# A change to a kernel

A Trainium2 kernel in raw Bass. Each change is traced through the code before it is run; then its result is given, and at the end why.

## The inputs

From the reference program:

~~~python
D_MODEL = 1024
BATCH = 1
SEQ = 256
DEPTH = 1
GRID_W = 64
HEAD_DIM = 64
NA_HEADS = 8
NA_KH_MAX = 8
NA_KW = 16
NA_WIDTH = NA_HEADS * HEAD_DIM
SWA_Q_HEADS = 8
SWA_KV_HEADS = 2
SWA_WINDOW = 128
SWA_BLOCK = 128
SWA_Q_WIDTH = SWA_Q_HEADS * HEAD_DIM
SWA_KV_WIDTH = SWA_KV_HEADS * HEAD_DIM
ROPE_THETA = 500000.0
ROPE_DIM = HEAD_DIM // 4
D_FF = 4 * D_MODEL
IN_WIDTH = 3 * NA_WIDTH + SWA_Q_WIDTH + 2 * SWA_KV_WIDTH + 2 * D_MODEL
IN_SPLITS = [
    NA_WIDTH,
    2 * NA_WIDTH,
    3 * NA_WIDTH,
    3 * NA_WIDTH + SWA_Q_WIDTH,
    3 * NA_WIDTH + SWA_Q_WIDTH + SWA_KV_WIDTH,
    3 * NA_WIDTH + SWA_Q_WIDTH + 2 * SWA_KV_WIDTH,
    3 * NA_WIDTH + SWA_Q_WIDTH + 2 * SWA_KV_WIDTH + D_MODEL,
]
DEEPNORM_ALPHA = (2.0 * DEPTH) ** 0.25
DEEPNORM_BETA = (8.0 * DEPTH) ** -0.25
LN_EPS = 1e-5
MASK_VALUE = -1e30
DEPTH_2 = 2
N_A = DEPTH_2 // 2
N_B = DEPTH_2 - N_A
POOL_WINDOWS = (2, 4, 8, 16)
N_POOL_GROUPS = len(POOL_WINDOWS)
N_KV_HEADS = 4
WINDOW = 128
def setup_inputs(seed=0):
    out = dict(first_inputs(seed))
    for name, value in second_inputs(seed + 1).items():
        if name != "x":
            out[name + "_2"] = value
    return out
def setup_inputs(seed=0):
    import zlib
    import numpy as np
    out = dict(_drawn_inputs(seed))
    spreads = {}
    factors = {'b_in': 6.442,
     'na_rpb': 8.0,
     'swa_sink': 8.0,
     'w_branch_swa': 2.695,
     'b_ff1': 3.956,
     'sinks_2': 3.289,
     'ffn_conv_b_2': 3.724}
    for name, (base, spread) in spreads.items():
        noise = np.random.default_rng([zlib.crc32(name.encode()), seed]).standard_normal(out[name].shape)
        drawn = base * np.exp(spread * noise) if base else spread * noise
        out[name] = __import__('jax').numpy.asarray(drawn.astype(out[name].dtype))
    for name, factor in factors.items():
        out[name] = (out[name] * factor).astype(out[name].dtype)
    return out
~~~

## The kernel

This version passes the check below. Parts that the changes do not touch are left out, as marked.

~~~python
from contextlib import ExitStack
import numpy as np
import concourse.bass as bass
from concourse import mybir
F32 = mybir.dt.float32
F32R = mybir.dt.float32r
BF16 = mybir.dt.bfloat16
I32 = mybir.dt.int32
ALU = mybir.AluOpType
ACT = mybir.ActivationFunctionType
AX_X = mybir.AxisListType.X
P = 128
T = 256
TT = T // P
D = 1024
DC = D // P
HD = 64
# ... lines 18 to 25 left out
ALPHA = float(2.0 ** 0.25)
# ... lines 27 to 30 left out
POOL_WINDOWS = (2, 4, 8, 16)
BAND0 = P + POOL_WINDOWS[-1]
BAND_W = BAND0 + P
UNIT = 2048
UC = UNIT // DC
WIDE = UNIT // 2
RING = 3
U_QKV = 0
U_GATE = U_QKV + 9
U_VALUE = U_QKV + 4
U_BRANCH = U_GATE + 8
U_WOUT = U_BRANCH + 4
U_FF = U_WOUT + 4
PAIRS1 = F1 // (2 * P)
U_POOL = U_FF + 2 * PAIRS1
U_GLU0 = U_POOL + 1
PAIRS2 = F2 // (2 * P)
U_KV = U_GLU0 + 3 * PAIRS2
U_Q = U_KV + 2
U_WO = U_Q + 4
U_GLU1 = U_WO + 4
N_UNITS = U_GLU1 + 3 * PAIRS2
SWAPS = {U_BRANCH + 1: U_BRANCH + 2, U_BRANCH + 2: U_BRANCH + 1, U_FF + 2 * PAIRS1 - 4: U_FF + 2 * PAIRS1 - 3, U_FF + 2 * PAIRS1 - 3: U_FF + 2 * PAIRS1 - 4}
# ... lines 54 to 61 stand in the diff
    if j == PAIRS2 - 1:
        return base + 3 * j - 2, base + 3 * j - 1
# ... lines 64 to 74 left out
def output_tile_units():
    units = list(range(U_QKV, U_BRANCH))
# ... lines 77 to 83 stand in the diff
    return 2 <= j < PAIRS1 - 2
FF_JOINT = PAIRS1 - 4
FF_JOINT_UNITS = [U_FF + 2 * j - 1 for j in range(PAIRS1) if ff_joint(j)]
FF_LAST_UNITS = [U_FF + 2 * PAIRS1 - 5, U_FF + 2 * PAIRS1 - 4]
def reads_before(n):
    if n in FF_JOINT_UNITS:
        return UP_INDEX[n]
    if n in FF_LAST_UNITS:
        return UP_INDEX[FF_LAST_UNITS[0]]
    return max([UP_INDEX[m] + 1 for m in UP_INDEX if m < n and glu_kind(m) == glu_kind(n)], default=0)
GATES_PAUSE = (1, 8)
OUT_MOST = 2
LN1, LN2, MIXPRE0, MIXPOST0, FFNPRE0, FFNPOST0, MIXPRE1, MIXPOST1, FFNPRE1, FFNPOST1 = range(10)
# ... lines 97 to 102 stand in the diff
         (FFNPRE1, BOTH),
         (FFNPOST1, 0), (FFNPOST1, 1)]
ROOT = {root: i for i, root in enumerate(ROOTS)}
HALF = D // 2
# ... lines 107 to 110 left out
X_LN0, X_O1, X_MIXED, X_LN1, X_POOL, X_FFN0, X_KV, X_Q, X_O2, X_FFN1 = range(10)
# ... lines 112 to 125 left out
    at, out = 0, {}
# ... lines 127 to 137 left out
        self.eng, self.sem, self.n, self.offset = eng, sem, 0, 0
    def link(self, ins):
        ins.then_inc(self.sem, 1)
        self.n += 1
        self.eng.wait_ge(self.sem, self.n + self.offset)
# ... lines 143 to 156 left out
class Looped:
    def __init__(self, i, ups, pairs):
        self.i, self.ups, self.pairs = i, ups, pairs
# ... lines 160 to 163 left out
    def up(self, q):
# ... lines 165 to 167 left out
STRAIGHT = Straight()
GLU_ROUNDS = (PAIRS2 - 5) // 2
def build(nc, x, w_stream, params, consts, bands, rpb, positions, out):
    ctx = ExitStack()
    with ctx:
        def sb(name, shape, dt=F32):
            return ctx.enter_context(nc.sbuf_tensor(name, shape, dt))
        def sem(name):
            return ctx.enter_context(nc.semaphore(name))
# ... lines 177 to 180 left out
        x_hi = [x_both[s][:, :, 0, :] for s in range(2)]
        x_lo = [x_both[s][:, :, 1, :] for s in range(2)]
# ... lines 183 to 187 left out
        ident = sb("ident", [P, P])
# ... lines 189 to 191 left out
        neg_sink1 = sb("neg_sink1", [P, HEADS_SWA])
        neg_sink2 = sb("neg_sink2", [P, HEADS_2])
        ident_bf = sb("ident_bf", [P, P], BF16)
# ... lines 195 to 207 stand in the diff
        stat = sb("stat", [P, 11, 8])
        square_sums = sb("square_sums", [P, 10, TT * 4])
        moments6 = sb("moments6", [P, TT, 2 * 6])
# ... lines 211 to 236 left out
        xn_tok = gates[:, 8:16, :].rearrange("p (t c) n -> p t (c n)", t=TT)
        pos_i = probs[0][:, 0:T].bitcast(I32)
# ... lines 239 to 250 stand in the diff
        def hi_of(n):
            return far_hi[n] if n in far_hi else w_hi[n % RING][:, :]
        def lo_of(n):
            return far_lo[n] if n in far_lo else w_lo[n % RING][:, :]
        def wide(w, c):
            return w.rearrange("p (h c n) -> p h c n", h=2, c=4)[:, :, c % 4, :]
# ... lines 257 to 264 stand in the diff
            both = ups[:, (2, 0)[kind]:(2, 0)[kind] + 2, :]
            return both[:, :, 0:T], both[:, :, T:2 * T]
        na_bank = [down[0], down[1], up[2], up[0]]
# ... lines 268 to 274 left out
        w_hi_ready = sem("w_hi_ready")
        w_lo_ready = sem("w_lo_ready")
        unit_done = sem("unit_done")
        up_read = sem("up_read")
        x_hi_ready = sem("x_hi_ready")
        x_ready = sem("x_ready")
# ... lines 281 to 288 left out
        trig_ready = sem("trig_ready")
# ... lines 290 to 318 left out
        rstd_ready = sem("rstd_ready")
        rows_done = sem("rows_done")
        rows_ready = sem("rows_ready")
        band_landed = sem("band_landed")
# ... lines 323 to 328 stand in the diff
        s_ready = sem("s_ready")
# ... lines 330 to 347 left out
        kv_lo_ready = sem("kv_lo_ready")
# ... lines 349 to 361 left out
        def ccol(name, c=0, n=1):
            return con[:, CON[name] + c:CON[name] + c + n]
        def shifted(handle, width, offset):
            return bass.AP(handle[:, :].tensor, offset + P, [[width, P], [-P, 2], [1, T]])
        def pair_view(ap):
            return ap.rearrange("p (t n) -> p t n", t=2)
        def twice(ap):
            return ap.unsqueeze(1).to_broadcast([P, 2, T])
# ... lines 370 to 373 left out
        def hi_ready(fill, c):
            return hi_count[fill] + (c // 2 if fill == X_MIXED else c) + 1
# ... lines 376 to 392 left out
        def _(sp):
# ... lines 394 to 399 left out
            def load_bias(rr):
                at = GRID_ROWS - 3 - rr
                sp.dma_start(bias_na[rr * GRID_W:(rr + 1) * GRID_W, :, :],
# ... lines 403 to 409 stand in the diff
                        sp.dma_start(w32[n % RING][:, :].rearrange("p (h n) -> p h n", h=2),
                                     w_stream[at:at + 2, :, part:part + WIDE].rearrange("h p n -> p h n"))\
# ... lines 412 to 506 left out
                def product(at, j, j0):
                    pool.wait_ge(gelu_ready, at.pair(j + 1))
                    pool.wait_ge(conv_ready, at.pair(j + 1))
                    if j > j0:
                        pool.wait_ge(mid_ready, PAIRS1 + at.pair(j))
                    g.tensor_tensor(glu_m, glu_g, glu_c[1], ALU.mult).then_inc(mid_f32, 1)
# ... lines 513 to 530 left out
        def _(act):
# ... lines 532 to 541 left out
            def next_split(at, n):
                if n + RING < N_UNITS:
                    split(at, n + RING)
# ... lines 545 to 808 left out
            for c in range(DC):
                if c % 4 == 0:
                    act.wait_ge(x_turned, 4 * TURN[FFNPOST0] + c // 2 + 2)
                a.activation(x_hi[X_KV % 2][:, c, P:T], turned_token(c, 1), ACT.Copy, scale=pcol("kv_g", c))\
                    .then_inc(x_hi_ready, 1)
            for t in range(TT):
                for q in range(2):
                    act.wait_ge(x_new, 4 * POST.index(FFNPOST0) + 2 * t + q + 1)
                    mean_square(MIXPRE1, t, q, tok(res, t, q), pre_squared)
            for c in range(DC):
                if c % 4 == 0:
                    act.wait_ge(x_ready, DC * X_KV + c + 4)
                a.activation(pair_view(x_hi[X_Q % 2][:, c, :]), turned_tokens(c), ACT.Copy, scale=pcol("mix_pre1", c))\
                    .then_inc(x_hi_ready, 1)
            spans2 = [(0, P), (P, P + T)]
# ... lines 824 to 832 stand in the diff
                act.wait_ge(pt_done, g - 2)
                for t, (lo, hi) in enumerate(spans2):
                    ins = a.activation(probs[g % 3][:, lo:hi], down[h % 2][:, lo:hi], ACT.Exp,
# ... lines 836 to 838 left out
            def sinks2(p):
# ... lines 840 to 858 stand in the diff
            next_split(STRAIGHT, U_Q + 1)
            for p in range(8):
                probs_out(16 + 2 * p, P + T)
                if p + 1 < 8:
                    exps2(2 * p + 2)
# ... lines 864 to 871 stand in the diff
            for t in range(TT):
                for q in range(2):
                    act.wait_ge(*((wo_done, q + 1) if t == 0 else (unit_done, U_WO + q + 3)))
# ... lines 875 to 879 left out
            act.wait_ge(x_new, 4 * POST.index(FFNPOST1) + 4)
            act.dma_start(out[P:T, HALF + HALF // 2:D], res[:, 1, HALF + HALF // 2:D]).then_inc(out_stored, 16)
        @block.tensor
        def _(pe):
            m = nc.tensor.matmul
            def product(out_ap, w_cols, slot, xh, xl, first, last):
                m(out_ap, w_hi[slot][:, w_cols:w_cols + P], xl, start=first, stop=False, skip_group_check=True)
                m(out_ap, w_hi[slot][:, w_cols:w_cols + P], xh, start=False, stop=False, skip_group_check=True)
                return m(out_ap, w_lo[slot][:, w_cols:w_cols + P], xh, start=False, stop=last, skip_group_check=True)
# ... lines 889 to 892 left out
            def wide_product(out_ap, xh, xl, hi, lo, c):
                m(out_ap, xl, wide(hi, c), start=(c == 0), stop=False, skip_group_check=True)
                m(out_ap, xh, wide(hi, c), start=False, stop=False, skip_group_check=True)
                return m(out_ap, xh, wide(lo, c), start=False, stop=(c == DC - 1), skip_group_check=True)
            def tile(at, n, t, fill, chunks_from=None):
                s = n % RING
                if t == 0:
                    pe.wait_ge(w_lo_ready, at.unit(n + 1))
                    if reads_before(n):
                        pe.wait_ge(up_read, at.up(reads_before(n)))
                for c in range(DC):
                    if chunks_from is not None and t == 0:
                        pe.wait_ge(x_ready, chunks_from + c + 1)
                    ins = product(up[s][:, t * T:(t + 1) * T], c * UC + t * P, s, x_hi[fill % 2][:, c, :],
                                  x_lo[fill % 2][:, c, :], c == 0, c == DC - 1)
                if t == 1:
                    ins.then_inc(unit_done, 1)
            def first_unit(n, fill, low="with", ahead_of_low=None, second_halves=None):
                s = n % RING
                pe.wait_ge(*((w_lo_ready, n + 1) if low == "with" else (w_hi_ready, n + 1)))
                if reads_before(n):
                    pe.wait_ge(up_read, reads_before(n))
                def term(w, x, c, first, last):
                    for t in range(2):
                        ins = m(up[s][:, t * T:(t + 1) * T], w[:, c * UC + t * P:c * UC + (t + 1) * P], x[:, c, :],
                                start=(first and c == 0 and t == 0), stop=(last and c == DC - 1), skip_group_check=True)
                    return ins
                for c in range(DC):
                    if c % 2 == 0 or fill != X_MIXED:
                        pe.wait_ge(x_hi_ready, hi_ready(fill, c))
                    term(hi_of(n), x_hi[fill % 2], c, True, False)
                    if low == "with":
                        term(lo_of(n), x_hi[fill % 2], c, False, False)
                    if second_halves is not None and c == 1:
                        second_halves()
                if low == "second":
                    pe.wait_ge(w_lo_ready, n + 1)
                    for c in range(DC):
                        term(lo_of(n), x_hi[fill % 2], c, False, False)
                for c in range(DC):
                    pe.wait_ge(x_ready, DC * fill + c + 1)
                    ins = term(hi_of(n), x_lo[fill % 2], c, False, low != "last")
                if ahead_of_low is not None:
                    ahead_of_low()
                if low == "last":
                    pe.wait_ge(w_lo_ready, n + 1)
                    for c in range(DC):
                        ins = term(lo_of(n), x_hi[fill % 2], c, False, True)
                ins.then_inc(unit_done, 1)
# ... lines 942 to 1030 left out
            def last_sums_by_bank(n, pairs):
                for t in range(TT):
                    for q in range(2):
                        for k, (slot, ready) in enumerate(pairs):
# ... lines 1035 to 1041 left out
                            if (t, q) == (1, 1):
                                ins.then_inc(unit_done, 1)
                        if (t, q) != (1, 1):
                            ins.then_inc(down_done, 1)
            def sum_unit(at, n, j, slots, first):
                s = n % RING
                pe.wait_ge(w_lo_ready, at.unit(n + 1))
# ... lines 1049 to 1053 left out
                                                slice(c * D + q * HALF, c * D + (q + 1) * HALF), s,
                                                first and c == 0, False)
# ... lines 1056 to 1065 stand in the diff
                for _ in range(count):
                    m(bank[:, 0:P + T], ident_bf[:, :], mask2_bf[:, :], start=True, stop=True, skip_group_check=True)
# ... lines 1068 to 1070 left out
            def turn_half(source, t, q, last, whole=None):
                for c in range(4 * q, 4 * q + 4):
                    if whole is not None and c == 4 * q + 2:
                        pe.wait_ge(*whole)
# ... lines 1075 to 1261 left out
            pe.wait_ge(up_read, U_BRANCH)
# ... lines 1263 to 1266 left out
            def wout_tile(n, t):
                s, (part, q) = n % RING, divmod(n - U_WOUT, 2)
                pe.wait_ge(w_lo_ready, n + 1)
                for c in range(4 * part, 4 * part + 4):
                    pe.wait_ge(x_ready, DC * X_MIXED + c + 1)
# ... lines 1272 to 1277 stand in the diff
            for n in (U_WOUT + 2, U_WOUT + 3):
                wout_tile(n, 0).then_inc(wout_done, 1)
            for n in (U_WOUT + 2, U_WOUT + 3):
# ... lines 1281 to 1287 stand in the diff
                        turn_half(s_tok, t, q, False)
            pe.wait_ge(ln1_part, 1)
# ... lines 1290 to 1367 left out
            def glu(base, fill, k_pre, k_post):
                layer = (U_GLU0, U_GLU1).index(base)
                first_glu_units(base, fill, k_pre, k_post)
                def units(at, j):
# ... lines 1372 to 1389 left out
            def turn_token(t, q):
                pe.wait_ge(x_new, 4 * POST.index(FFNPOST0) + 2 * t + q + 1)
                for c in range(4 * q, 4 * q + 4):
                    ins = nc.tensor.transpose(turned_token(c, t), res[:, t, c * P:(c + 1) * P], ident[:, :])
                    if t and c % 2:
# ... lines 1395 to 1443 stand in the diff
                else:
# ... lines 1445 to 1450 left out
                for half in range(2):
                    m(down[half][:, 0:P + T], ident_bf[:, :], mask2_bf[:, :], start=False, stop=True,
                      skip_group_check=True).then_inc(s_done, 1)
            def attend2(h):
                def v(half, kc):
                    kv = 2 * (h // 8) + half
                    return v_tok2[:, kc, kv * HD:(kv + 1) * HD]
                attend_pair(16 + h, h // 2, X_O2, v, causal_attend)
# ... lines 1459 to 1465 stand in the diff
                if t == 1 and c % 4 == 3:
                    ins.then_inc(unit_done, 1)
# ... lines 1468 to 1470 left out
            OUT_SECOND = {2: (0, 1), 3: (0, 2), 4: (0, 3), 5: (0, 4), 6: (0, 5), 7: (0, 6)}
# ... lines 1472 to 1516 stand in the diff
                for q in range(2):
# ... lines 1518 to 1522 left out
        def _(dve):
            v = nc.vector
            chain = Chain(dve, dve_chain)
            def split(at, n):
                s = n % RING
                dve.wait_ge(w_hi_ready, at.unit(n + 1))
                v.tensor_tensor(lo_of(n), w32[s][:, :], hi_of(n).bitcast(F32), ALU.subtract).then_inc(w_lo_ready, 1)
            def next_split(at, n):
                if n + RING < N_UNITS:
                    split(at, n + RING)
# ... lines 1533 to 1584 left out
            def rotate(r, bank, tiles, count, cos, sin):
                dve.wait_ge(rot_done, r)
                src = bank[:, 0:count * T].rearrange("p (t n) -> p t n", t=count)
                t_ = tmp_rot[r % 2][:, 0:count, :]
                v.tensor_tensor(t_, src, sin.unsqueeze(1).to_broadcast([P, count, T]), ALU.mult).then_inc(rot_read, 1)
                chain.link(v.tensor_tensor(proj[:, tiles:tiles + count, :], proj[:, tiles:tiles + count, :],
                                           cos.unsqueeze(1).to_broadcast([P, count, T]), ALU.mult))
                dve.wait_ge(rot_read, r)
                v.tensor_tensor(proj[:, tiles:tiles + count, :], proj[:, tiles:tiles + count, :], t_, ALU.add)\
                    .then_inc(rot_ready, 1)
# ... lines 1595 to 1600 left out
            for n in range(U_QKV, U_GATE - 1):
# ... lines 1602 to 1606 left out
                if n == U_QKV + 1:
                    dve.wait_ge(vec_turned, 1)
                    v.tensor_copy(vec_rows[:, :], aux[:, 0:P]).then_inc(vec_copied, 1)
                if n == U_QKV + 2:
                    dve.wait_ge(const_ready, 1)
# ... lines 1612 to 1618 stand in the diff
                    rotate(1, down[0], 12, 2, ccol("cos1", 0, T), ccol("sin1", 0, T))
            def scores_out(h, bias, spans, neg_sink, width):
# ... lines 1621 to 1623 left out
                dst, src = scores[h % 2][:, 0:width], down[h % 2][:, 0:width]
                if width == 2 * T:
                    dst, src = pair_view(dst), pair_view(src)
# ... lines 1627 to 1640 left out
            def denominators(h, with_sink):
                dve.wait_ge(p_ready, h + 1)
                src = small[:, 1, 2 * h:2 * h + 2]
                if with_sink:
                    chain.link(v.tensor_tensor(small[:, 3, 2 * h:2 * h + 2], src, small[:, 2, 2 * h:2 * h + 2], ALU.add))
                    src = small[:, 3, 2 * h:2 * h + 2]
# ... lines 1647 to 1696 left out
            def mixed(half):
# ... lines 1698 to 1704 left out
                for gr in range(2 * half, 2 * half + 2):
                    dve.wait_ge(x_hi_ready, hi_count[X_MIXED] + gr + 1)
                    v.scalar_tensor_tensor(out=x_lo[X_MIXED % 2][:, 2 * gr:2 * gr + 2, :],
                                           in0=raw[:, 2 * gr:2 * gr + 2, :], scalar=0.5,
                                           in1=x_hi[X_MIXED % 2][:, 2 * gr:2 * gr + 2, :].bitcast(F32),
                                           op0=ALU.mult, op1=ALU.subtract).then_inc(x_ready, 2)
# ... lines 1711 to 1715 left out
            next_split(STRAIGHT, U_BRANCH + 2)
# ... lines 1717 to 1725 stand in the diff
                    out_, a_, b_ = stat[:, k, 0:TT], sums[:, :, 0], sums[:, :, 1]
                else:
                    out_, a_, b_ = stat[:, k, t:t + 1], sums[:, t, 0:1], sums[:, t, 1:2]
                dve.wait_ge(*count)
                v.scalar_tensor_tensor(out=out_, in0=a_, scalar=RMS_EPS, in1=b_, op0=ALU.add, op1=ALU.add)\
                    .then_inc(var_ready, 1)
            def lower(fills):
                for name, which in fills:
                    for c in range(DC):
                        dve.wait_ge(x_hi_ready, hi_count[which] + (c | 1) + 1)
# ... lines 1736 to 1798 left out
            def scale_pool_weights():
                dve.wait_ge(w_landed[U_POOL % RING], STRAIGHT.landed(U_POOL))
# ... lines 1801 to 1803 left out
                v.tensor_tensor(w, w, gain.to_broadcast([P, len(POOL_WINDOWS), 2, UC]), ALU.mult).then_inc(pool_w_scaled, 1)
            relu_square(STRAIGHT, 0)
# ... lines 1806 to 1811 stand in the diff
                    ff_units(at, j)
            ff_units(STRAIGHT, PAIRS1 - 3)
# ... lines 1814 to 1823 left out
            def scale_later_band():
                dve.wait_ge(rstd_ready, ROOT[MIXPRE0, 1] + 1)
                part = band_parts[:, :, BAND0:BAND_W]
# ... lines 1827 to 1899 left out
            def glu_pair(at, base, layer, j, k_pre):
                first = PAIRS2 * layer
                units = glu_ups(base, j)
                ends = j == PAIRS2 - 1
                for kind in range(2):
                    n = units[kind]
                    upper, u = glu_halves(kind)[0], glu_u[kind][:, :, 2:T + 2]
                    if joint(j):
                        dve.wait_ge(low_copied, FF_JOINT + 2 * at.pair(j) + kind - 1 + layer * JOINT_UNITS)
                        chain.link(v.tensor_tensor(u, upper, pair_view(probs[kind][:, :]), ALU.add))
# ... lines 1910 to 1916 stand in the diff
                        next_split(at, units[kind])
                    dve.wait_ge(conv_first, 2 * at.pair(first + j) + kind + 1)
                    dve.wait_ge(up_read, at.up(UP_INDEX[n] + 1))
# ... lines 1920 to 1960 left out
            for t in range(TT):
                for c in range(DC):
                    dve.wait_ge(*((x_hi_ready, hi_count[X_KV] + (c | 3) + 1) if t else (kv_hi_ready, (c | 3) + 1)))
                    v.scalar_tensor_tensor(out=x_lo[X_KV % 2][:, c, t * P:(t + 1) * P], in0=turned_token(c, t),
                                           scalar=pcol("kv_g", c), in1=x_hi[X_KV % 2][:, c, t * P:(t + 1) * P].bitcast(F32),
                                           op0=ALU.mult, op1=ALU.subtract).then_inc(x_ready if t else kv_lo_ready, 1)
            dve.wait_ge(w_lo_ready, U_GLU0 + 3 * PAIRS2 + 1)
            next_split(STRAIGHT, U_GLU0 + 3 * PAIRS2 - 2)
            variance(MIXPRE1, BOTH, (pre_squared, 4 * PRE.index(MIXPRE1) + 8))
            for c in range(DC):
                dve.wait_ge(x_hi_ready, hi_count[X_Q] + (c | 3) + 1)
                v.scalar_tensor_tensor(out=pair_view(x_lo[X_Q % 2][:, c, :]), in0=turned_tokens(c),
# ... lines 1973 to 1986 stand in the diff
                for t, (lo, hi) in enumerate(((0, P), (P, P + T))):
                    ins = v.tensor_reduce(small[:, 0, 2 * g + t:2 * g + t + 1], down[h % 2][:, lo:hi], AX_X, ALU.max,
                                          negate=True)
                chain.link(ins)
                v.tensor_scalar(small[:, 0, 2 * g:2 * g + 2], small[:, 0, 2 * g:2 * g + 2], SCALE, neg_sink2[:, h:h + 1],
                                ALU.mult, ALU.min).then_inc(negmax_ready, 1)
            def sinks2(p):
                g = 16 + 2 * p
                dve.wait_ge(negmax_ready, g + 2)
                v.tensor_tensor(small[:, 2, 2 * g:2 * g + 4].rearrange("p (h t) -> p h t", h=2),
                                small[:, 0, 2 * g:2 * g + 4].rearrange("p (h t) -> p h t", h=2),
                                pcol("sink2", 2 * p, 2).unsqueeze(2).to_broadcast([P, 2, 2]), ALU.add).then_inc(sink_added, 1)
            def totals(p):
                for h in (2 * p, 2 * p + 1):
                    if h == 2 * p:
# ... lines 2002 to 2008 stand in the diff
            next_split(STRAIGHT, U_Q)
            totals(0)
            for p in range(8):
                if p and p != BETWEEN_MAXIMA:
                    attention_out(X_O2, p - 1)
                if p + 1 < 8:
                    maxima(2 * p + 2)
                    if p == BETWEEN_MAXIMA:
# ... lines 2017 to 2030 stand in the diff
            mix_sums(MIXPOST1, wo_bank, row_b, 1, (row_b_landed, 32))
# ... lines 2032 to 2038 left out
def weight_stream(i):
# ... lines 2040 to 2053 left out
    units = list(columns(w_in))
    swa = i["w_branch_swa"][0][head_columns(SWA_ORDER)]
    for half in range(2):
# ... lines 2057 to 2075 left out
        rows = np.concatenate([i["ffn_conv_w_2"][layer], i["ffn_conv_b_2"][layer][None]])
# ... lines 2077 to 2098 left out
    half = HD // 8
# ... lines 2100 to 2106 left out
    table = {
        "na_mask": masked((ck >= start) & (ck < start + KW)),
        "swa_mask": masked(np.abs(j - p) <= 128),
        "mask2": masked((p - k2 >= 0) & (p - k2 < 128)),
        "cos1": np.cos(ang), "sin1": np.sin(ang) * np.where(d < half, -1.0, 1.0),
        "perm1": eye[partner1].T, "perm2": eye[partner2].T,
# ... lines 2113 to 2124 left out
    first = rpb.shape[1] // 2 - (GRID_ROWS - 1)
# ... lines 2126 to 2146 left out
~~~

## The check

Each version is built for the chip and then run in the instruction-level simulator with its race detector on. The run must end, and the outputs must be finite and agree with the reference within bounds. A version can fail by a data race, a semaphore race, a deadlock, NaN or inf, wrong values, a read of memory that it has not written, or a refusal by the build. The simulator fills memory that was never written with NaN and refuses most reads of bytes that still belong to an earlier tile.

## Change 1, to the kernel above

~~~diff
--- before.py
+++ after.py
@@ -54,8 +54,7 @@
 for _base in (U_GLU0, U_GLU1):
     _at = _base + 3 * (PAIRS2 - 2) + 1
     SWAPS.update({_at: _at + 1, _at + 1: _at + 2, _at + 2: _at})
-SWAPS.update({U_KV: U_KV + 1, U_KV + 1: U_KV})
-STREAM_BREAKS = ((U_BRANCH + 1, U_FF), (U_FF + 2 * PAIRS1 - 4, U_POOL), (U_GLU0 + 3 * PAIRS2 - 5, U_Q), (U_WO, U_GLU1), (U_GLU1 + 3 * PAIRS2 - 5, N_UNITS))
+STREAM_BREAKS = ((U_BRANCH + 1, U_FF), (U_FF + 2 * PAIRS1 - 4, U_POOL), (U_GLU0 + 3 * PAIRS2 - 5, U_GLU1), (U_GLU1 + 3 * PAIRS2 - 5, N_UNITS))
 def stream_unit(n):
     return SWAPS.get(n, n)
 def glu_ups(base, j):
@@ -77,7 +76,6 @@
     units += [U_FF] + [U_FF + 1 + 2 * j for j in range(PAIRS1 - 2)] + [U_FF + 2 * PAIRS1 - 4]
     for base in (U_GLU0, U_GLU1):
         units += [n for j in range(PAIRS2) for n in glu_ups(base, j)]
-    units += list(range(U_KV, U_WO))
     return sorted(units)
 UP_INDEX = {n: q for q, n in enumerate(output_tile_units())}
 def ff_joint(j):
@@ -97,6 +95,7 @@
 S_LN0 = 10
 POST = (MIXPOST0, FFNPOST0, MIXPOST1, FFNPOST1)
 PRE = (FFNPRE0, MIXPRE1, FFNPRE1)
+ROWS = (FFNPRE0, FFNPRE1)
 BOTH = TT
 ROOTS = [(LN1, 0), (LN1, 1), (LN2, 0), (MIXPRE0, 0), (LN2, 1), (MIXPRE0, 1), (MIXPOST0, 0), (MIXPOST0, 1),
          (FFNPRE0, BOTH), (FFNPOST0, 0), (FFNPOST0, 1), (MIXPRE1, BOTH), (MIXPOST1, 0), (MIXPOST1, 1),
@@ -195,13 +194,14 @@
         mask2_bf = sb("mask2_bf", [P, P + T], BF16)
         cos2 = sb("cos2", [P, T])
         sin2 = sb("sin2", [P, T])
+        turns2 = sb("turns2", [P, TT, 2, HD])
         res = sb("res", [P, TT, D])
         proj = sb("proj", [P, 18, T])
         raw = proj[:, 0:DC, :]
         s_tok = proj[:, 0:DC, :].rearrange("p (t c) n -> p t (c n)", t=TT)
         h_feat = proj[:, DC:2 * DC, :]
         pre_junk = [proj[:, c, :].bitcast(BF16) for c in (8, 9, 16, 17)]
-        rows = [sb(f"rows{s}", [P, T]) for s in range(2)]
+        rows = sb("rows", [P, T])
         vec_cols = sb("vec_cols", [P, P])
         vec_rows = sb("vec_rows", [P, P])
         vec_store = nc.dram_tensor("vec_store", (N_VECTORS * D,), F32, kind="Internal").ap()
@@ -239,12 +239,17 @@
         tmp_rot = [gates[:, 12:14, :], gates[:, 14:16, :]]
         angle = [scores[0][:, 0:T], scores[0][:, T:2 * T], scores[1][:, 0:T], scores[1][:, T:2 * T]]
         v_tok2 = v_tok[:, :, 0:4 * HD]
+        rotated = [proj[:, a:a + 2, :] for a in (2, 12, 14, 16, 12)]
         ups = ctx.enter_context(nc.psum_tensor("ups", [P, RING + 1, 2 * T], F32))
         up = [ups[:, b, :] for b in (0, 2, 3)]
         aux = ups[:, 1, :]
         downs = ctx.enter_context(nc.psum_tensor("downs", [P, 4, 2 * T], F32))
         down = [downs[:, b, :] for b in (0, 2, 1, 3)]
-        wo_bank = [[up[U_WO % RING], up[(U_WO + 1) % RING]], [aux, up[(U_WO + 2) % RING]]]
+        kv_bank = [ups[:, 2, :], ups[:, 3, :]]
+        query_bank = [ups[:, 0, :], ups[:, 1, :]]
+        wide_bank = [ups[:, 2, :], ups[:, 3, :]]
+        turned_bank = [down[0], down[1], ups[:, 0, :], ups[:, 1, :], ups[:, 0, :]]
+        wo_bank = [[ups[:, 2, :], ups[:, 1, :]], [ups[:, 3, :], ups[:, 0, :]]]
         far_hi = {U_WO + 2: x_both[X_Q % 2][:, 0:DC // 2, :, :].rearrange("p c s n -> p (c s n)")}
         far_lo = {U_WO + 2: x_both[X_Q % 2][:, DC // 2:DC, :, :].rearrange("p c s n -> p (c s n)")}
         slot_free = {U_WO + 2: U_WO, U_GLU1 + 1: U_WO}
@@ -257,8 +262,6 @@
         diff = [*up, aux]
         value_bank = [up[U_VALUE % RING], up[(U_VALUE + 1) % RING]]
         wout_bank = [[down[0], down[1]], [up[2], up[0]]]
-        def row_bank(k):
-            return aux if k == MIXPRE1 else down[0]
         def glu_bank(kind, t):
             return ups[:, (2, 0)[kind] + t, :]
         def glu_halves(kind):
@@ -323,6 +326,14 @@
         rot_done = sem("rot_done")
         rot_read = sem("rot_read")
         rot_ready = sem("rot_ready")
+        sin_signed = sem("sin_signed")
+        tables_turned = sem("tables_turned")
+        v2_ready = sem("v2_ready")
+        wide_done = sem("wide_done")
+        qk_read = sem("qk_read")
+        qk_rotated = sem("qk_rotated")
+        qk_turned = sem("qk_turned")
+        qk_ready = sem("qk_ready")
         v_turned = sem("v_turned")
         v_ready = sem("v_ready")
         s_done = sem("s_done")
@@ -403,7 +414,7 @@
                              rpb[:, :, at * GRID_W:(at + BIAS_ROWS) * GRID_W]).then_inc(bias_landed, 16)
             def load_unit(n):
                 sp.wait_ge(w_lo_ready, n - RING + 1)
-                for first, count in ((U_VALUE, 2), (U_WOUT, 4), (U_WO, 4)):
+                for first, count in ((U_VALUE, 2), (U_WOUT, 4), (U_KV, 2), (U_Q + 2, 2), (U_WO, 4)):
                     if first <= n < first + count:
                         tiles = count // 2
                         at, part = first + (n - first) % tiles * 2, (n - first) // tiles * WIDE
@@ -824,9 +835,9 @@
             ACT_SPLITS = {0: U_Q + 2, 2: U_Q + 3, 4: U_WO, 5: U_WO + 1, 6: U_WO + 2}
             def sink2(h):
                 return pcol("sink2", h)
-            def projected(n, tiles):
-                act.wait_ge(unit_done, n + 1)
-                a.activation(proj[:, tiles:tiles + 2, :], pair_view(up[n % RING][:, :]), ACT.Copy).then_inc(up_read, 1)
+            def turned_copy(i, tiles):
+                act.wait_ge(qk_turned, i + 1)
+                a.activation(proj[:, tiles:tiles + 2, :], pair_view(turned_bank[i][:, :]), ACT.Copy).then_inc(qk_ready, 1)
             def exps2(h):
                 g = 16 + h
                 act.wait_ge(negmax_ready, g + 1)
@@ -840,19 +851,18 @@
                 g = 16 + 2 * p
                 act.wait_ge(sink_added, p + 1)
                 a.activation(small[:, 2, 2 * g:2 * g + 4], small[:, 2, 2 * g:2 * g + 4], ACT.Exp).then_inc(sink_ready, 1)
-            act.wait_ge(unit_done, U_KV + 1)
+            next_split(STRAIGHT, U_KV - 1)
+            next_split(STRAIGHT, U_KV)
+            act.wait_ge(unit_done, U_KV + 2)
             act.wait_ge(rstd_ready, ROOT[MIXPRE1, BOTH] + 1)
             for kc in range(TT):
-                ins = a.activation(v_tok2[:, kc, :], up[U_KV % RING][:, kc * UC:(kc + 1) * UC], ACT.Copy,
+                ins = a.activation(v_tok2[:, kc, :], kv_bank[kc][:, UC:2 * UC], ACT.Copy,
                                    scale=stat[:, MIXPRE1, 2 + kc:3 + kc])
-            ins.then_inc(up_read, 1)
-            next_split(STRAIGHT, U_KV - 1)
-            next_split(STRAIGHT, U_KV)
-            projected(U_KV + 1, 0)
+            ins.then_inc(v2_ready, 1)
             next_split(STRAIGHT, U_KV + 1)
-            projected(U_Q, 4)
+            turned_copy(0, 0)
             next_split(STRAIGHT, U_Q)
-            projected(U_Q + 1, 6)
+            turned_copy(1, 4)
             exps2(0)
             exps2(1)
             sinks2(0)
@@ -864,8 +874,11 @@
                     exps2(2 * p + 3)
                     sinks2(p + 1)
                 probs_out(16 + 2 * p + 1, P + T)
-                if p < 2:
-                    projected(U_Q + 2 + p, 8 + 2 * p)
+                if p == 0:
+                    turned_copy(2, 6)
+                if p == 2:
+                    turned_copy(3, 8)
+                    turned_copy(4, 10)
                 if p in ACT_SPLITS:
                     next_split(STRAIGHT, ACT_SPLITS[p])
                 attention_out(16 + 2 * p + 1, X_O2, p)
@@ -1056,10 +1069,10 @@
                 ins.then_inc(unit_done, 1)
             def spread(k):
                 pe.wait_ge(rstd_ready, ROOT[k, BOTH] + 1)
-                if PRE.index(k):
-                    pe.wait_ge(rows_ready, PRE.index(k))
+                if ROWS.index(k):
+                    pe.wait_ge(rows_ready, ROWS.index(k))
                 for t in range(TT):
-                    ins = m(row_bank(k)[:, t * P:(t + 1) * P], stat[:, k, 2 + t:3 + t].to_broadcast([P, P]), ident[:, :],
+                    ins = m(down[0][:, t * P:(t + 1) * P], stat[:, k, 2 + t:3 + t].to_broadcast([P, P]), ident[:, :],
                             start=True, stop=True, skip_group_check=True)
                 ins.then_inc(rows_done, 1)
             def keep_busy(bank, count):
@@ -1272,6 +1285,14 @@
                     ins = wide_product(wout_bank[t][q][:, :], xm_hi[:, c, t * P:(t + 1) * P], xm_lo[:, c, t * P:(t + 1) * P],
                                        w_hi[s][:, :], w_lo[s][:, :], c)
                 return ins
+            def turn_tables():
+                pe.wait_ge(trig_ready, 2)
+                pe.wait_ge(sin_signed, 1)
+                for t in range(TT):
+                    for k, table in enumerate((cos2, sin2)):
+                        at = (2 * t + k) * P
+                        ins = nc.tensor.transpose(aux[:, at:at + P], table[:, t * P:(t + 1) * P], ident[:, :])
+                ins.then_inc(tables_turned, 1)
             for n in (U_WOUT, U_WOUT + 1):
                 wout_tile(n, 0)
                 wout_tile(n, 1).then_inc(unit_done, 1)
@@ -1281,7 +1302,8 @@
                 wout_tile(n, 1).then_inc(unit_done, 1)
             for t in range(TT):
                 if t:
-                    keep_busy(up[1], 11)
+                    turn_tables()
+                    keep_busy(up[1], 8)
                 else:
                     for q in range(2):
                         pe.wait_ge(ln1_ready, q + 1)
@@ -1395,49 +1417,92 @@
                         ins.then_inc(x_turned, 1)
                 if t == 0:
                     ins.then_inc(kv_turned, 1)
-            def value_term(t, c, x, w):
-                return m(up[U_KV % RING][:, t * UC:(t + 1) * UC], x[X_KV % 2][:, c, t * P:(t + 1) * P],
-                         w[:, c * UC:(c + 1) * UC], start=(t == 0 and c == 0 and x is x_hi and w is v_hi),
-                         stop=(c == DC - 1 and x is x_lo), skip_group_check=True)
-            v_hi, v_lo = hi_of(U_KV), lo_of(U_KV)
+            def kv_term(t, c, x, w, start=False, stop=False):
+                return m(kv_bank[t][:, :], x[X_KV % 2][:, c, t * P:(t + 1) * P], wide(w(U_KV + c // 4), c), start=start,
+                         stop=stop, skip_group_check=True)
+            def kv_upper(t, c):
+                if c == 4:
+                    pe.wait_ge(w_hi_ready, U_KV + 2)
+                kv_term(t, c, x_hi, hi_of, start=(c == 0))
+                if c < 4:
+                    kv_term(t, c, x_hi, lo_of)
             turn_token(0, 0)
             turn_token(0, 1)
             pe.wait_ge(w_lo_ready, U_KV + 1)
-            pe.wait_ge(up_read, reads_before(U_KV))
+            pe.wait_ge(up_read, UP_INDEX[U_GLU1])
             for c in range(DC):
                 pe.wait_ge(kv_hi_ready, c + 1)
-                value_term(0, c, x_hi, v_hi)
-                value_term(0, c, x_hi, v_lo)
+                kv_upper(0, c)
             turn_token(1, 0)
             turn_token(1, 1)
             for c in range(DC):
                 pe.wait_ge(x_hi_ready, hi_ready(X_KV, c))
-                value_term(1, c, x_hi, v_hi)
-                value_term(1, c, x_hi, v_lo)
+                kv_upper(1, c)
+            for part in range(2):
+                for t in range(TT):
+                    for c in range(4 * part, 4 * part + 4):
+                        pe.wait_ge(*((x_ready, DC * X_KV + c + 1) if t else (kv_lo_ready, c + 1)))
+                        ins = kv_term(t, c, x_lo, hi_of)
+                if part == 0:
+                    ins.then_inc(unit_done, 1)
+            pe.wait_ge(w_lo_ready, U_KV + 2)
+            for t in range(TT):
+                for c in range(4, DC):
+                    ins = kv_term(t, c, x_hi, lo_of, stop=(c == DC - 1))
+            ins.then_inc(unit_done, 1)
+            def turn_rotated(i):
+                pe.wait_ge(qk_rotated, i + 1)
+                for f in range(2):
+                    for t in range(TT):
+                        ins = nc.tensor.transpose(turned_bank[i][:, f * T + t * P:f * T + (t + 1) * P],
+                                                  rotated[i][:, t, f * P:(f + 1) * P], ident[:, :])
+                ins.then_inc(qk_turned, 1)
+            def turn_rotated_wide(t):
+                pe.wait_ge(qk_rotated, 4 + t)
+                if t == 0:
+                    pe.wait_ge(qk_ready, 3)
+                whole = rotated[3 + t].rearrange("p a n -> p (a n)")
+                for f in range(4):
+                    ins = nc.tensor.transpose(turned_bank[3 + f // 2][:, f % 2 * T + t * P:f % 2 * T + (t + 1) * P],
+                                              whole[:, f * P:(f + 1) * P], ident[:, :])
+                    if t and f % 2:
+                        ins.then_inc(qk_turned, 1)
+            def query_term(n, t, c, x, w, start=False, stop=False):
+                return m(query_bank[n - U_Q][:, t * UC:(t + 1) * UC], x[X_Q % 2][:, c, t * P:(t + 1) * P],
+                         w(n)[:, c * UC:(c + 1) * UC], start=start, stop=stop, skip_group_check=True)
+            def query_tile(n, t):
+                if t == 0:
+                    pe.wait_ge(w_lo_ready, n + 1)
+                for c in range(DC):
+                    query_term(n, t, c, x_lo, hi_of, start=(t == 0 and c == 0))
+                    query_term(n, t, c, x_hi, hi_of)
+                    ins = query_term(n, t, c, x_hi, lo_of, stop=(c == DC - 1))
+                if t == 1:
+                    ins.then_inc(unit_done, 1)
+            pe.wait_ge(w_hi_ready, U_Q + 1)
             for c in range(DC):
-                pe.wait_ge(kv_lo_ready, c + 1)
-                value_term(0, c, x_lo, v_hi)
+                pe.wait_ge(x_hi_ready, hi_ready(X_Q, c))
+                for t in range(TT):
+                    query_term(U_Q, t, c, x_hi, hi_of, start=(t == 0 and c == 0))
             for c in range(DC):
-                pe.wait_ge(x_ready, DC * X_KV + c + 1)
-                ins = value_term(1, c, x_lo, v_hi)
+                pe.wait_ge(x_ready, DC * X_Q + c + 1)
+                for t in range(TT):
+                    query_term(U_Q, t, c, x_lo, hi_of)
+            turn_rotated(0)
+            pe.wait_ge(w_lo_ready, U_Q + 1)
+            for c in range(DC):
+                for t in range(TT):
+                    ins = query_term(U_Q, t, c, x_hi, lo_of, stop=(c == DC - 1))
             ins.then_inc(unit_done, 1)
-            def partners(n, first_tile):
-                pe.wait_ge(up_read, UP_INDEX[n] + 1)
-                for t in range(2):
-                    ins = m(up[n % RING][:, t * T:(t + 1) * T], ccol("perm2", 0, P), proj[:, first_tile + t, :],
-                            start=(t == 0), stop=True, skip_group_check=True)
-                ins.then_inc(rot_done, 1)
-            first_unit(U_KV + 1, X_KV, "last", lambda: spread(MIXPRE1))
-            first_unit(U_Q, X_Q, "last", lambda: partners(U_KV + 1, 0))
-            tile(STRAIGHT, U_Q + 1, 0, X_Q)
-            partners(U_Q, 4)
-            tile(STRAIGHT, U_Q + 1, 1, X_Q)
+            query_tile(U_Q + 1, 0)
+            turn_rotated(1)
+            query_tile(U_Q + 1, 1)
             causal = [(0, 0, P), (P, 1, T)]
             causal_turn = [(0, 0), (P, P), (2 * P, 2 * P)]
             causal_attend = [(0, 0, T, 0), (1, T, P, P)]
             def score2(h):
                 if h % 4 == 0:
-                    pe.wait_ge(rot_ready, 3 + 2 + h // 4)
+                    pe.wait_ge(qk_ready, 2 + h // 4)
                 if h == 0:
                     pe.wait_ge(x_new, 4 * POST.index(FFNPOST0) + 4)
                     pe.wait_ge(mask_ready, 1)
@@ -1459,7 +1524,7 @@
             def out_chunk(q, c, t):
                 n = U_WO + c // 4 * 2 + q
                 pe.wait_ge(w_lo_ready, n + 1)
-                pe.wait_ge(rot_read, (6, 8)[q])
+                pe.wait_ge(*((qk_ready, 5) if q else (qk_read, 5)))
                 pe.wait_ge(x_ready, DC * X_O2 + c + 1)
                 ins = wide_product(wo_bank[t][q][:, :], x_hi[X_O2 % 2][:, c, t * P:(t + 1) * P],
                                    x_lo[X_O2 % 2][:, c, t * P:(t + 1) * P], hi_of(n), lo_of(n), c)
@@ -1472,45 +1537,43 @@
             def out_pair(q, c):
                 for t in range(TT):
                     out_chunk(q, c, t)
-            def query_half(t, half):
-                n = U_Q + 3
-                s = n % RING
-                if t == 0 and half == 0:
-                    pe.wait_ge(w_lo_ready, n + 1)
-                    pe.wait_ge(up_read, reads_before(n))
-                for c in range(4 * half, 4 * half + 4):
-                    ins = product(up[s][:, t * T:(t + 1) * T], c * UC + t * P, s, x_hi[X_Q % 2][:, c, :],
-                                  x_lo[X_Q % 2][:, c, :], c == 0, c == DC - 1)
-                if t == 1 and half == 1:
+            def wide_queries(t, first, last):
+                n = U_Q + 2 + first // 4
+                pe.wait_ge(w_lo_ready, n + 1)
+                for c in range(first, last):
+                    ins = wide_product(wide_bank[t][:, :], x_hi[X_Q % 2][:, c, t * P:(t + 1) * P],
+                                       x_lo[X_Q % 2][:, c, t * P:(t + 1) * P], hi_of(n), lo_of(n), c)
+                if t == 1 and last % 4 == 0:
                     ins.then_inc(unit_done, 1)
+                elif last == DC:
+                    ins.then_inc(wide_done, 1)
             score2(0)
-            pe.wait_ge(rot_read, 4)
-            tile(STRAIGHT, U_Q + 2, 0, X_Q)
-            partners(U_Q + 1, 6)
+            pe.wait_ge(qk_read, 1)
+            pe.wait_ge(v2_ready, 1)
+            wide_queries(0, 0, 4)
             for p in range(8):
                 if p + 1 < 8:
                     score2(2 * p + 2)
                 if p == 0:
-                    tile(STRAIGHT, U_Q + 2, 1, X_Q)
-                    pe.wait_ge(up_read, UP_INDEX[U_KV] + 1)
-                if p == 1:
-                    partners(U_Q + 2, 8)
+                    wide_queries(1, 0, 4)
                 if p == 2:
-                    partners(U_Q + 3, 10)
+                    turn_rotated_wide(0)
                 if p == 3:
                     out_pair(1, 0)
                 turn(16 + 2 * p, causal_turn)
-                if p == 0:
-                    pe.wait_ge(rot_read, 5)
                 if p < 2:
-                    query_half(p, 0)
+                    wide_queries(p, 4, 6)
                 else:
                     out_pair(*OUT_FIRST[p])
                 turn(16 + 2 * p + 1, causal_turn)
+                if p == 0:
+                    turn_rotated(2)
                 if p < 2:
-                    query_half(p, 1)
+                    wide_queries(p, 6, 8)
                 else:
                     out_pair(*OUT_SECOND[p])
+                if p == 2:
+                    turn_rotated_wide(1)
                 attend2(2 * p)
             out_pair(1, DC - 2)
             for t in range(TT):
@@ -1612,7 +1675,7 @@
                     v.tensor_copy(ident_bf[:, :], ident[:, :])
                     v.tensor_copy(mask2_bf[:, :], ccol("mask2", 0, P + T)).then_inc(mask_ready, 1)
                     dve.wait_ge(trig_ready, 2)
-                    chain.link(v.tensor_scalar(sin2[:, :], sin2[:, :], ccol("sign2"), None, ALU.mult))
+                    v.tensor_scalar(sin2[:, :], sin2[:, :], ccol("sign2"), None, ALU.mult).then_inc(sin_signed, 1)
                 if n in (U_QKV + 4, U_QKV + 5):
                     first_base(n - U_QKV - 4)
                 if n == U_QKV + 6:
@@ -1717,9 +1780,9 @@
             mixed(1)
             next_split(STRAIGHT, U_BRANCH + 3)
             def rows_out(k):
-                dve.wait_ge(rows_done, PRE.index(k) + 1)
-                v.tensor_copy(rows[k % 2][:, 0:T], row_bank(k)[:, 0:T]).then_inc(rows_ready, 1)
-                dve.wait_ge(rows_ready, PRE.index(k) + 1)
+                dve.wait_ge(rows_done, ROWS.index(k) + 1)
+                v.tensor_copy(rows[:, 0:T], down[0][:, 0:T]).then_inc(rows_ready, 1)
+                dve.wait_ge(rows_ready, ROWS.index(k) + 1)
             def variance(k, t, count):
                 sums = sums_of(k)
                 if t == BOTH:
@@ -1806,6 +1869,8 @@
             next_split(STRAIGHT, U_FF)
             for j in range(1, 4):
                 ff_units(STRAIGHT, j)
+            dve.wait_ge(tables_turned, 1)
+            chain.link(v.tensor_copy(turns2[:, :, :, :], aux.rearrange("p (t k n) -> p t k n", t=TT, k=2)[:, :, :, 0:HD]))
             with dve.Fori(0, (PAIRS1 - 7) // 3) as i:
                 at = Looped(i, 3, 3)
                 for j in range(4, 7):
@@ -1910,7 +1975,7 @@
                         upper = u
                     else:
                         dve.wait_ge(unit_done, at.unit(n + 1))
-                    v.tensor_tensor(u, upper, twice(rows[k_pre % 2][:, 0:T]), ALU.mult).then_inc(up_read, 1)
+                    v.tensor_tensor(u, upper, twice(rows[:, 0:T]), ALU.mult).then_inc(up_read, 1)
                     if n == base:
                         next_split(at, n - 1)
                     if not (ends and kind):
@@ -1973,14 +2038,38 @@
                                        scalar=pcol("mix_pre1", c), in1=pair_view(x_hi[X_Q % 2][:, c, :]).bitcast(F32),
                                        op0=ALU.mult, op1=ALU.subtract).then_inc(x_ready, 1)
             next_split(STRAIGHT, U_GLU0 + 3 * PAIRS2 - 1)
+            dve.wait_ge(rstd_ready, ROOT[MIXPRE1, BOTH] + 1)
+            for t in range(TT):
+                ins = v.tensor_scalar(turns2[:, t, :, :], turns2[:, t, :, :], stat[:, MIXPRE1, 2 + t:3 + t], None, ALU.mult)
+            chain.link(ins)
+            def turn_table(t0, tiles, k, heads, first, last):
+                return turns2[:, t0:t0 + tiles, k, first:last].unsqueeze(2).to_broadcast([P, tiles, heads, last - first])
+            def rotate_tokens(i, src, t0, tiles, heads):
+                def by_head(ap):
+                    return ap.rearrange("p t (h d) -> p t h d", d=HD)
+                half = HD // 2
+                shape = dict(t=tiles)
+                flat = tmp_rot[i % 2].rearrange("p a n -> p (a n)").rearrange("p (t n) -> p t n", **shape)
+                dst = rotated[i].rearrange("p a n -> p (a n)").rearrange("p (t n) -> p t n", **shape)
+                for first in (0, half):
+                    v.tensor_tensor(by_head(flat)[:, :, :, first:first + half],
+                                    by_head(src)[:, :, :, half - first:HD - first],
+                                    turn_table(t0, tiles, 1, heads, first, first + half), ALU.mult)
+                v.tensor_tensor(by_head(dst), by_head(src), turn_table(t0, tiles, 0, heads, 0, HD), ALU.mult)\
+                    .then_inc(qk_read, 1)
+                dve.wait_ge(qk_read, i + 1)
+                v.tensor_tensor(dst, dst, flat, ALU.add).then_inc(qk_rotated, 1)
+            def rotate_query(i):
+                dve.wait_ge(unit_done, U_Q + i)
+                rotate_tokens(i, pair_view(query_bank[i - 1][:, :]), 0, TT, 4)
+            def rotate_wide(t):
+                dve.wait_ge(*((unit_done, U_Q + 4) if t else (wide_done, 1)))
+                rotate_tokens(3 + t, wide_bank[t][:, :].unsqueeze(1), t, 1, 8)
+            dve.wait_ge(unit_done, U_KV + 2)
+            rotate_tokens(0, ups[:, 2:4, 0:UC], 0, TT, 4)
             next_split(STRAIGHT, U_KV)
-            rows_out(MIXPRE1)
-            for table in (cos2, sin2):
-                ins = v.tensor_tensor(table[:, :], table[:, :], rows[MIXPRE1 % 2][:, 0:T], ALU.mult)
-            chain.link(ins)
-            rotate(4, up[(U_KV + 1) % RING], 0, 2, cos2[:, :], sin2[:, :])
+            rotate_query(1)
             next_split(STRAIGHT, U_KV + 1)
-            rotate(5, up[U_Q % RING], 4, 2, cos2[:, :], sin2[:, :])
             def maxima(h):
                 g = 16 + h
                 dve.wait_ge(s_done, g + 1)
@@ -2002,7 +2091,7 @@
                         dve.wait_ge(sink_ready, p + 1)
                     denominators(16 + h, True)
             BETWEEN_MAXIMA = 5
-            DVE_SPLITS = {0: U_Q + 1, 1: U_Q + 2, 3: U_Q + 3, 5: U_WO}
+            DVE_SPLITS = {1: U_Q + 1, 2: U_Q + 2, 3: U_Q + 3, 5: U_WO}
             maxima(0)
             maxima(1)
             sinks2(0)
@@ -2017,14 +2106,14 @@
                         attention_out(X_O2, p - 1)
                     maxima(2 * p + 3)
                     sinks2(p + 1)
-                if p in (0, 2):
-                    rotate(6 + p, up[(U_Q + 1 + p) % RING], 6 + 2 * p, 2, cos2[:, :], sin2[:, :])
+                if p == 0:
+                    rotate_query(2)
                 if p in DVE_SPLITS:
                     next_split(STRAIGHT, DVE_SPLITS[p])
                 if p + 1 < 8:
                     totals(p + 1)
-                if p == 1:
-                    rotate(6 + p, up[(U_Q + 1 + p) % RING], 6 + 2 * p, 2, cos2[:, :], sin2[:, :])
+                if p < 2:
+                    rotate_wide(p)
             dve.wait_ge(pn_ready, 32)
             next_split(STRAIGHT, U_WO + 1)
             attention_out(X_O2, 7)
~~~

### Trace

1. The hunks, in order.
- SWAPS loses the U_KV swap; STREAM_BREAKS merges U_Q..U_WO into one run.
- output_tile_units drops U_KV..U_WO-1, so those units no longer count on up_read.
- ROWS = (FFNPRE0, FFNPRE1); one `rows` buffer; new SBUF `turns2` [P,2,2,64].
- `rotated` = proj tiles 2, 12, 14, 16, 12 (two each). PSUM: kv_bank and wide_bank = ups 2,3; query_bank = ups 0,1; turned_bank = downs 0, downs 2, ups 0, 1, 0; wo_bank re-mapped. row_bank goes.
- Eight new semaphores.
- load_unit: wide loads for (U_KV,2) and (U_Q+2,2).
- ACT: turned_copy replaces projected; v_tok2 comes from kv_bank[kc][:, 256:512]; splits move ahead.
- PE: spread on down[0]; turn_tables into aux; kv_term, query_term, turn_rotated, turn_rotated_wide, wide_queries; new waits in score2 and out_chunk.
- DVE: sin_signed; rows_out; turns2 copy; rotate_tokens; DVE_SPLITS key 0 becomes 1, 1 becomes 2.

2. Unit numbers and up_read. With K = U_KV: U_Q = K+2, U_WO = K+6. `UP_INDEX[U_GLU1]` is now the number of reads before the second GLU. The removed block took the up_read increments of v_tok2 and projected with it, matching the dropped units. `pe.wait_ge(up_read, UP_INDEX[U_GLU1])` therefore waits for every GLU0 read of ups before kv_bank is written. Consistent.

3. Do the weight halves match the waits? For count 2: tiles = 1, at = first, part = 0 or WIDE. `wide` views each slot as h=2, c=4, n=256: [P,2,256] = 512 moving columns, one bank. Unit K carries chunks 0-3, K+1 chunks 4-7. kv_upper waits w_lo_ready K+1 first, w_hi_ready K+2 at c=4, and w_lo_ready K+2 before the last loop. Each hi or lo read has its wait. Whether column block h=0 is keys depends on weight_stream lines left out.

4. kv accumulation. Each t has its own bank, start at c=0 only. unit_done K+1 fires after part 0, which holds the last reads of unit K's slot; K+2 fires after the last loop. ACT's `next_split(U_KV - 1)` splits unit K+2 and `next_split(U_KV)` splits K+3, which reuses unit K's slot; ACT's `split` body is left out.

5. Who reads kv_bank after unit_done K+2? ACT: `act.wait_ge(unit_done, U_KV + 2)`, `act.wait_ge(rstd_ready, ...)`, then two activations reading `kv_bank[kc][:, UC:2 * UC]`, ups banks 2 and 3, columns 256-511, all 128 partitions. DVE: `dve.wait_ge(unit_done, U_KV + 2)`, then `rotate_tokens(0, ups[:, 2:4, 0:UC], 0, TT, 4)`, three tensor_tensor reads of banks 2 and 3, columns 0-255. Is one ordered after the other? ACT increments v2_ready; only PE waits on it. DVE increments qk_read; ACT never waits on it before these copies. Inside rotate_tokens no wait precedes the first read. DVE's earlier waits are rstd_ready, w_hi_ready in `next_split(U_GLU0 + 3 * PAIRS2 - 1)` (unit K+2, which ACT splits before its copies) and x_hi_ready, all met ahead of ACT's reads. ACT's earlier waits reach DVE only at points before rotate_tokens(0). Both engines are released by the same increment. The Trainium skill, PSUM — Partial Sum Buffer, states that ScalarE and VectorE on one bank and quadrant collide even when both only read and touch disjoint columns, and that colliding readers get wrong data. In the old code ACT read up[K%3] and DVE read other banks after rot_done. This pair is new and unordered: a PSUM bank conflict.

6. turn_tables into aux. PE waits trig_ready 2 and sin_signed 1, so cos2 and the signed sin2 are complete. Four fp32 transposes fill columns 0, 128, 256, 384. wout_bank uses down[0], down[1], ups 3 and ups 0, not ups 1. The DVE copy waits tables_turned but comes only after ff_units 1-3; whether PE or ACT touches aux between those points lies in lines left out. The view (t k n) with n=128, cut to 64, matches turns2.

7. turns2 scaling. The copy is chain-linked; the two tensor_scalar calls touch separate t halves and the link on the second precedes rotate_tokens. stat is covered by the rstd_ready wait.

8. rotate_tokens on DVE. One PSUM input per instruction. The add waits qk_read i+1, incremented by the third instruction, behind the two flat writes in the same FIFO. tmp_rot[i%2] is rewritten at i+2; the add of round i precedes the qk_read wait of round i+1, which precedes those writes. For wide rounds: flat [P,1,512], 8 heads, src [P,1,512]. Shapes agree. The half swap uses 32, matching perm2 only if that table is a half rotation, which is left out.

9. rotated[4] reuses proj 12-13 of rotated[1]. PE's turn_rotated(1) reads them before unit_done U_Q+4 is incremented later in PE order; rotate_wide(1) waits on that. Closed by `dve.wait_ge(unit_done, U_Q + 4)`. rotated[0] at proj 2-3 is not overwritten by turned_copy targets 0, 4, 6, 8, 10.

10. turned_bank. turn_rotated(0) writes down[0], copied at qk_turned 1; turn_rotated(1) writes down[1], copied at qk_turned 2. score2(0) waits qk_ready 2, after both copies, before scores overwrite these banks. Earlier readers of down in the FFNPOST0 sums: the x_new wait stands in score2 only, but PE has already waited x_new 4 in turn_token(1,1). turn_rotated(2) writes ups 0, read by rotate_query(1); qk_rotated 3 follows it. turn_rotated_wide(0) writes ups 1 and ups 0: qk_rotated 4 covers rotate_query(2), qk_ready 3 covers turned_copy(2). qk_turned counts: 1, 2, 3, then 4 at f=1 and 5 at f=3 of t=1. ACT reads ups 1 at count 4 while f=2,3 write ups 0: different banks.

11. Are ups 0 and 1 free for the queries? turned_tokens are read by ACT and DVE for X_Q while query terms begin; its bank definition is left out. wide_queries waits qk_read 1 and v2_ready 1 before writing ups 2, 3, which closes the overwrite but not step 5.

12. Cycles, p = 0 to 3. score2(2) needs no qk_ready; score2(4) at p=1 needs qk_ready 3: turn_rotated(2) at PE p=0 needs rotate_query(2) at DVE p=0, needing unit_done U_Q+2, given earlier; ACT copies after probs_out(17) at p=0. score2(8) at p=3 needs qk_ready 4, given at ACT p=2 after turn_rotated_wide(1), which needs rotate_wide(1) at DVE p=1 and unit_done U_Q+4 at PE p=1. rotate_wide(0) needs wide_done from PE p=0, which needs w_lo U_Q+4; DVE makes it in `next_split(U_Q)` before the loop, after ACT's matching split, and that unit's slot (U_Q) is freed before. out_pair(1,0) at p=3 needs w_lo of U_WO+1, from DVE p=2. OUT_FIRST at p=2 is left out; q=0 needs qk_read 5 and w_lo U_WO+1, both by DVE p=1. No cycle appears.

13. wo_bank: q=0 uses ups 2, 3 after qk_read 5; q=1 uses ups 1, 0 after qk_ready 5. Both are the last readers' counts.

14. Forecast. The waits, counts and bank reuse close except step 5, where ACT and DVE read ups banks 2 and 3 with no order on any schedule. It comes before the attention loop, so it is met ahead of anything later. The check should stop on a PSUM bank conflict; a pass needs the detector to let two readers through.

Verdict before the run: it fails with a data race (chance of passing: 30 in 100).

### Result

The version failed with a data race.

~~~text
PsumBankConflict: PSUM bank conflict (core 0): DVE READ(ups) and the earlier Activation READ(ups) both use PSUM bank 2, partitions 0-31, and nothing orders them: the earlier instruction is Activation instruction #413 and engine DVE is only synchronized with Activation instructions through #411.
Prior Instruction I-1452 : ACT Activation wait:S[rstd_ready]>=12 out=[dt.float32@v_tok_set:[[1024, 128], [1, 256]]] in=[dt.float32@ups_set+1280:[[2048, 128], [1, 256]], 0, dt.float32@stat_set+50:[[88, 128], [1, 1]], 0] func=ActivationFunctionType.Copy 
Current Instruction I-7839 : DVE TensorTensor wait:S[unit_done]>=93 out=[dt.float32@gates_set+3072:[[4096, 128], [64, 8], [1, 32]]] in=[dt.float32@ups_set+1056:[[2048, 128], [512, 2], [64, 4], [1, 32]], dt.float32@turns2_set+64:[[256, 128], [128, 2], [0, 4], [1, 32]]] op=AluOpType.mult 
~~~

## Trying a fix

Step 5 found this fault. ACT's I-1452 reads `ups_set+1280`, bank 2 from column 256, for `v_tok2`; DVE's I-7839 reads `ups_set+1056`, bank 2 from column 32, in `rotate_tokens(0, ...)`. Both follow `unit_done`, and only PE waits on `v2_ready`, so DVE is synchronized through ACT #411, short of #413.

~~~diff
--- before.py
+++ after.py
@@ -2067,4 +2067,5 @@
                 rotate_tokens(3 + t, wide_bank[t][:, :].unsqueeze(1), t, 1, 8)
             dve.wait_ge(unit_done, U_KV + 2)
+            dve.wait_ge(v2_ready, 1)
             rotate_tokens(0, ups[:, 2:4, 0:UC], 0, TT, 4)
             next_split(STRAIGHT, U_KV)
~~~

`v2_ready` rises with the second ACT copy, so DVE enters banks 2 and 3 after both. ACT needs only `unit_done` U_KV + 2, `rstd_ready` and its splits of U_KV + 2 and U_KV + 3 before that; none appears to need the rotation, so no cycle is seen. No other printed bank has unordered ACT and DVE readers. The remaining risk is a hidden fault in left-out lines, such as `weight_stream` or the users of `aux`. Chance of passing: 85 in 100.

The patched version passed the check.

The run confirms that the one wait is enough in the simulator; the patched version was not run on a chip. It cures the fault, and the whole change stays. It gives up any overlap of the key rotation with ACT's value copies and with the split of U_KV + 3 ahead of them; DVE's own split of U_KV + 2 already waited for ACT's split of that unit. The mirror order, ACT waiting for `qk_read` 1 before its copies, is another place to mend. No run tested a single hunk alone.

## Why change 1 failed

The rule comes from the check's message and from the Trainium skill, PSUM — Partial Sum Buffer: two engines may not use one bank and quadrant at once, even as readers of disjoint columns. On a chip, overlapping reads could raise the error and give wrong values or keys. Before the change, ACT's value copy had `up[U_KV % RING]` to itself: `rows_out(MIXPRE1)` read `aux`, and the first two rotations read the other two `up` banks.

The trace in hindsight. Step 5 decided it, and step 14's doubt about two readers is settled: the check refuses them.

Step 10's "x_new 4" gives the wrong count: `POST.index(FFNPOST0)` is 1, so `turn_token(1, 1)` waits for 4 + 2 + 1 + 1 = 8, the same count as in `score2`. The order that the step draws from that wait stands.

Steps 3, 4, 6, 8, 11 and 12 rested in part on left-out lines. The patched version passes with those lines unchanged, so in the simulator they brought no further fault. The trace named no second fault.

To carry over. When a change packs two results into one PSUM bank and ScalarE and VectorE each read one part in the same quadrant, check that waits, direct or through another engine, order one reader after the other; a shared wait on the producer releases both at once, and disjoint columns do not help.
